# A change to a kernel

A Trainium2 kernel in raw Bass. Each change is traced through the code before it is run; then its result is given, and at the end why.

## The inputs

From the reference program:

~~~python
D_MODEL = 2048
BATCH = 1
SEQ = 256
DEPTH = 1
N_DIFF_HEADS = 8
DIFF_QK_DIM = 64
DIFF_V_DIM = 2 * DIFF_QK_DIM
N_DSA_HEADS = 8
DSA_HEAD_DIM = 128
N_IDX_HEADS = 16
IDX_DIM = 64
INDEX_TOPK = 256
D_FF = ((8 * D_MODEL // 3 + 255) // 256) * 256
ROPE_THETA = 500000.0
ROPE_FRACTION = 4
Q_BLOCK = 128
ADA_CHUNKS = 6
RMS_EPS = 1e-6
DIFF_Q = N_DIFF_HEADS * 2 * DIFF_QK_DIM
DIFF_K = N_DIFF_HEADS * 2 * DIFF_QK_DIM
DIFF_V = N_DIFF_HEADS * DIFF_V_DIM
DSA_Q = N_DSA_HEADS * DSA_HEAD_DIM
DSA_K = DSA_HEAD_DIM
DSA_V = DSA_HEAD_DIM
IDX_Q = N_IDX_HEADS * IDX_DIM
IDX_K = IDX_DIM
IDX_W = N_IDX_HEADS
PROJ_SIZES = (DIFF_Q, DIFF_K, DIFF_V, DSA_Q, DSA_K, DSA_V, IDX_Q, IDX_K, IDX_W)
PROJ_TOTAL = sum(PROJ_SIZES)
MIX_WIDTH = DIFF_V + N_DSA_HEADS * DSA_HEAD_DIM
GRID_W = 64
N_META = 16
EPS = 1e-6
NEG_INF = -1e30
NA_HEADS = 8
NA_HEAD_DIM = 128
NA_WIN_ROWS = 8
NA_WIN_COLS = 16
NA_COL_BLOCK = 16
NA_KEY_COLS = NA_COL_BLOCK + NA_WIN_COLS
MLA_HEADS = 8
MLA_Q_RANK = 512
def setup_inputs(seed=0):
    out = dict(first_inputs(seed))
    for name, value in second_inputs(seed + 1).items():
        if name != "x":
            out[name + "_2"] = value
    return out
def setup_inputs(seed=0):
    import zlib
    import numpy as np
    out = dict(_drawn_inputs(seed))
    spreads = {}
    factors = {'g_ffn_post': 3.429,
     'lambda_q1': 8.0,
     'na_q_g_2': 3.783,
     'na_k_g_2': 3.006,
     'na_meta_bias_2': 11.905,
     'mla_cq_g_2': 4.405,
     'mla_q_g_2': 4.319,
     'mla_k_g_2': 4.763,
     'conv_b_2': 30.433,
     'na_rpb_2': 5.655,
     'na_out_g_2': 2.758,
     'mla_out_g_2': 2.79,
     'ffn_norm_g_2': 4.083}
    for name, (base, spread) in spreads.items():
        noise = np.random.default_rng([zlib.crc32(name.encode()), seed]).standard_normal(out[name].shape)
        drawn = base * np.exp(spread * noise) if base else spread * noise
        out[name] = __import__('jax').numpy.asarray(drawn.astype(out[name].dtype))
    for name, factor in factors.items():
        out[name] = (out[name] * factor).astype(out[name].dtype)
    return out
~~~

## The kernel

This version passes the check below. Parts that the changes do not touch are left out, as marked.

~~~python
from contextlib import ExitStack
import numpy as np
import concourse.bass as bass
from concourse import mybir
F32 = mybir.dt.float32
F32R = mybir.dt.float32r
I32 = mybir.dt.int32
ALU = mybir.AluOpType
ACT = mybir.ActivationFunctionType
P = 128
T = 256
TM = 272
TQ = 258
KC = 16
FC = 44
NEG = -1.0e30
USED = -3.0e38
BIG = 3.0e38
TILE = 1024
SHIFT_A, SCALE_A, GATE_A, SHIFT_F, SCALE_F, GATE_F = range(0, 96, 16)
# ... lines 21 to 39 left out
VECS = [("b_ada", 96), ("g_attn_pre", 16), ("g_attn_post", 16), ("g_ffn_pre", 16), ("g_ffn_post", 16),
# ... lines 41 to 48 left out
COFF = {}
# ... lines 50 to 52 left out
RPB_ROW = 160
def spread(main, extra, share=1.0):
    out, done = [], 0
    for i, m in enumerate(main):
# ... lines 57 to 59 left out
        done = max(done, upto)
# ... lines 61 to 101 left out
class Engine:
    def __init__(self, sem):
        self.sem, self.n, self.queue, self.seen = sem, 0, [], {}
    def put(self, fn, after=(), signal=True):
        waits = {}
        for sem, value in flat(after):
            if value > self.seen.get(sem.num, 0):
                self.seen[sem.num] = value
                waits[sem.num] = (sem, value)
        if signal:
            self.n += 1
        self.queue.append((fn, list(waits.values()), signal))
        return (self.sem, self.n) if signal else None
    def emit(self, engine):
        for fn, waits, signal in self.queue:
            for sem, value in waits:
                engine.wait_ge(sem, value)
            ins = fn(engine)
            if signal:
                ins.then_inc(self.sem, 1)
class Ring:
    def __init__(self, items, free=None):
        self.items, self.i = items, 0
        self.free = free if free is not None else {k: [] for k in range(len(items))}
    def take(self):
        k = self.i
        self.i = (k + 1) % len(self.items)
        after = self.free[k]
        assert after is not None, "buffer still in use"
        self.free[k] = None
# ... lines 132 to 142 stand in the diff
    LIMIT = 229344
    at = [BASE]
    seq = [0]
# ... lines 146 to 170 left out
    V = Engine(sem("dve"))
    A = Engine(sem("act"))
    G = Engine(sem("pool"))
    PE = Engine(sem("pe"))
    SP = Engine(None)
    dma_sems = {}
    def f32(ap):
        return ap.bitcast(F32)
    def load(dst, src, name, engine=None, after=()):
        s = dma_sems[name] = sem(name)
        e = engine or SP
        e.put(lambda q: q.dma_start(dst, src).then_inc(s, 16), after, signal=False)
        return (s, 16)
    def act(o, i, fn, after=(), **kw):
        return A.put(lambda e: e.activation(o, i, fn, **kw), after)
    def tt(o, a, b, op, after=(), eng=None):
        return (eng or V).put(lambda e: e.tensor_tensor(o, a, b, op), after)
    def ts(o, a, s0, s1, op0, op1=None, after=(), eng=None, **kw):
# ... lines 189 to 191 left out
    def stt(o, a, s, b, op0, op1, after=()):
        return V.put(lambda e: e.scalar_tensor_tensor(out=o, in0=a, scalar=s, in1=b, op0=op0, op1=op1), after)
    def ttr(o, a, b, scale, init, op0, op1, acc, after=()):
        return V.put(lambda e: e.tensor_tensor_reduce(o, a, b, scale, init, op0, op1, acc), after)
    def mm(o, w, x, start, stop, after=(), signal=False):
        return PE.put(lambda e: e.matmul(o, w, x, start=start, stop=stop, skip_group_check=True), after, signal)
    def tr(o, i, after=(), signal=False):
        k = i.shape[0]
# ... lines 200 to 208 stand in the diff
    whi = keep([P, RW, TILE], F32R, "whi")
    wlo = keep([P, RW, TILE], F32R, "wlo")
    cst = keep([P, NCONST], F32, "cst")
# ... lines 212 to 215 left out
    mul = keep([P, 4, 16], F32, "mul")
# ... lines 217 to 222 left out
    swap = cst[:, COFF["swap"]:COFF["swap"] + 128]
    causal = cst[:, COFF["causal"]:COFF["causal"] + 256]
# ... lines 225 to 229 left out
    def v_(name, i=0, n=1):
        return vec[:, VOFF[name] + i:VOFF[name] + i + n]
# ... lines 232 to 236 left out
        def take(self):
            b = self.ids[self.i % len(self.ids)]
            self.i += 1
            after = bank_free[b]
            assert after is not None, f"bank {b} in use"
            bank_free[b] = None
            return b, ps[b], after
    def give(b, *tokens):
        bank_free[b] = list(tokens)
    HID = R0 + 33024
    TMP = HID + 90112
    NTMP = LIMIT - TMP
    hidh = place([P, FC, T], F32R, HID, "hidh")
# ... lines 250 to 252 left out
    stage_sem = [sem(f"stage{i}") for i in range(RS)]
# ... lines 254 to 258 left out
    def stream_dma():
        while st["dma"] < len(plan) and st["dma"] - st["done"] < RS:
            t = st["dma"]
            s = t % RS
            SP.put(lambda q, t=t, s=s: q.dma_start(stage[:, s, :], wst[t]).then_inc(stage_sem[s], 16),
# ... lines 264 to 298 left out
    def later(n, fn):
        pending.append([n, fn])
    def tick():
        due = []
        for p in pending:
            p[0] -= 1
            if p[0] <= 0:
                due.append(p)
        for p in due:
            pending.remove(p)
            p[1]()
    def drain():
        while pending:
            tick()
    def gemm(count, banks, moving, width, done):
        acc = {}
        for _ in range(count):
# ... lines 316 to 322 stand in the diff
                if first:
                    b, bank, free = banks.take()
                    acc[key] = [b, bank, 0, gemm_n(mat)]
# ... lines 326 to 334 left out
                o = bank[:, 0:w]
                mm(o, wh, xh[:, 0:w], first, False, [hi_tok, tok, free])
                mm(o, wh, xl[:, 0:w], False, False)
# ... lines 338 to 352 stand in the diff
    def gemm_n(mat):
        return halves.get(mat, KCHUNKS[mat])
    def run(main, sides=(), rate=1.0):
        live = list(sides)
        credit = 0.0
        for _ in main:
# ... lines 359 to 375 left out
    def rms(o, src, n, after, bias=None):
# ... lines 377 to 399 left out
    extra = [HID + 45056 + 4096 * i for i in range(3)]
    part = [place([P, 2, 512], F32, slot[g], f"part{g}") for g in range(11)]
    xr = place([P, KC, T], F32, HID + 57344, "xr")
    mxh = place([P, 8, T], F32R, HID + 57344, "mxh")
# ... lines 404 to 407 left out
    mdh = place([P, 8, T], F32R, R0, "mdh")
    mdl = place([P, 8, T], F32R, R0 + 8192, "mdl")
    cb_load = load(cb[:, :], bass.AP(cvec.tensor, 0, [[0, P], [1, 2048]]), "ld_c")
    vec_load = load(vec[:, :], vecs, "ld_vec")
# ... lines 412 to 420 left out
    meta_load = load(X[:, :, T:TM], metaT, "ld_meta", A)
# ... lines 422 to 440 left out
    for dst, quarter in ((sinT, 0.0), (cosT, 0.25)):
# ... lines 442 to 444 left out
        for c in (C1, C2, C3):
            t = ts(r2, kk, -c, None, ALU.mult, None, [t], G)
            t = tt(rr, src, r2, ALU.add, [t], G)
            src = rr
        if quarter:
            t = ts(rr, rr, H1, H2, ALU.add, ALU.add, [t], G)
# ... lines 451 to 456 stand in the diff
    for kc in range(KC):
        s = act(xsq[kc % 4], X[:, kc, 0:T], ACT.Square, [x_load[kc // 4], sq_free[kc % 4]])
        t = mm(bank[:, 0:T], ones[:, :], xsq[kc % 4], kc == 0, kc == KC - 1, [s, ones_tok], signal=True)
# ... lines 460 to 463 left out
    for kc in range(KC):
# ... lines 465 to 485 left out
    def make_h(k0, k1):
        n = k1 - k0
        tsh = mod_chunks(SHIFT_A + k0, n)
        tsc = gain(mul[:, 0, k0:k1], SCALE_A + k0, n, v_("g_attn_pre", k0, n), True)
        for kc in range(k0, k1):
# ... lines 491 to 499 left out
    def project():
        pump()
        make_h(*PASSES[0])
        for pi, (k0, k1) in enumerate(PASSES):
            lastp = pi == len(PASSES) - 1
            for g in range(11):
# ... lines 506 to 509 left out
                last = None
                for kp in range(k0 // 2, k1 // 2):
                    (what, g_, kp_), k, hi_tok, lo_tok = next_tile()
                    assert (what, g_, kp_) == ("x", g, kp)
                    for i in range(2):
# ... lines 515 to 517 left out
                        for tb in range(2):
# ... lines 519 to 524 left out
                            last = mm(o, hl[:, kc, c], wh, False, en, signal=(i == 1)) or last
# ... lines 526 to 554 left out
    ab = Banks([3, 4, 5, 6, 7])
# ... lines 556 to 561 left out
        x1 = v[:, :, :, 0:half]
        x2 = v[:, :, :, half:2 * half]
# ... lines 564 to 575 left out
        b, bank, free = ab.take()
# ... lines 577 to 588 left out
    m1 = place([P, KC, T], F32, slot[0], "m1")
# ... lines 590 to 658 left out
    def lock(pipe, n):
        for t in range(n + len(pipe) - 1):
            for s in range(len(pipe) - 1, -1, -1):
                i = t - s
                if 0 <= i < n:
                    r = pipe[s](i)
                    if r is not None:
                        yield from r
            yield
    def indexer():
        while not ("ik" in T_ and len(T_.get("iq1", [])) == 2):
            yield
        last = {}
        for p in range(8):
# ... lines 673 to 688 left out
            for h in range(2):
                for qb, n, buf, e in work:
                    dst = sc[:, 128 * qb:128 * qb + n]
# ... lines 692 to 724 left out
    def transposed_p(E, after, key):
        b, bank, free = ab.take()
        for i in range(3):
            t = tr(bank[:, P * i:P * i + P], E[:, (0, 128, 256)[i]:(0, 128, 256)[i] + P], [after, free], signal=(i == 2))
        r, buf, fr = ptring.take()
        e = act(buf[:, :], bank[:, 0:384], ACT.Copy, [t, fr])
        give(b, e)
        return t, r, buf, e
    def weighted_v(v0, v1, buf, after):
        b, bank, free = ab.take()
# ... lines 735 to 737 left out
    dsa = {}
    mix_tok = {}
    SD = float(128 ** -0.5)
    def dsa_steps():
        while not ("M" in T_ and len(T_.get("sq1", [])) == 2):
            yield
        def s0(h):
# ... lines 745 to 750 left out
            r, E, fr = ering.take()
# ... lines 752 to 760 left out
            dsa[h] = dict(r=r, E=E, es=es, c=c)
        def s1(h):
            d = dsa[h]
            E, c = d["E"], d["c"]
            t = V.put(lambda e: e.reciprocal(stat[:, c:c + 2], stat[:, c + 2:c + 4]), [d["es"]])
# ... lines 766 to 772 stand in the diff
            d = dsa[h]
            b, bank, t = weighted_v(part[IKS][:, 0, 256:384], part[IKS][:, 1, 256:384], d["buf"], [d["e"], fin[IKS]])
            ptring.give(d["pr"], t)
            T_["dsa_pv"] = t
            a = act(mxh[:, h, :], bank[:, 0:256], ACT.Copy, [t, h_tok[15], xr_done()])
# ... lines 778 to 784 stand in the diff
    def diff_steps():
        while not (len(T_.get("dq0", [])) == 2 and ("kz", 3) in T_ and 15 in mix_tok and PROJECTED):
            yield
        now = [(V.sem, V.n), (A.sem, A.n), (PE.sem, PE.n), (G.sem, G.n)]
# ... lines 789 to 791 left out
        def s0(h):
# ... lines 793 to 802 left out
            r, E, fr = ering.take()
# ... lines 804 to 817 left out
        def s1(h):
            d = diff[h]
            E, c = d["E"], d["c"]
            t = V.put(lambda e: e.reciprocal(stat[:, c:c + 4], stat[:, c + 4:c + 8]), [d["es"]])
            u = ts(stat[:, c + 1:c + 4:2], stat[:, c + 1:c + 4:2], nlam, None, ALU.mult, None, [t, lam_tok])
            ns = []
            for qb in range(2):
                ns.append(ts(E[:, 0, seg[qb]], E[:, 0, seg[qb]], stat[:, c + 2 * qb:c + 2 * qb + 1], None, ALU.mult, None, [t]))
# ... lines 826 to 832 stand in the diff
            d = diff[h]
            g = DV0 if h < 4 else DV1
            c0 = 128 * (h % 4)
            b, bank, t = weighted_v(part[g][:, 0, c0:c0 + 128], part[g][:, 1, c0:c0 + 128], d["buf"], [d["e"], fin[g]])
# ... lines 837 to 843 left out
        def s3(h):
# ... lines 845 to 848 left out
            rk, R, fr = rring.take()
# ... lines 850 to 852 left out
            t = stt(f[:, :], d["o"][:, :], gdiff, R[:, :], ALU.mult, ALU.mult, [e, d["a2"], fr, gdiff_tok])
            oring.give(d["ro"], t)
            rring.give(rk, t)
            a = act(mdh[:, h, :], f[:, :], ACT.Copy, [t, PROJECTED])
# ... lines 857 to 863 stand in the diff
    PROJECTED.append((PE.sem, PE.n))
    n = 0
    while 15 not in mix_tok:
        for s in list(sides):
            if next(s, "end") == "end":
                sides.remove(s)
# ... lines 870 to 876 stand in the diff
    phase = {"half": 0}
    def o_moving(mat, kc):
        return (mxh[:, kc - 8, :], mxl[:, kc - 8, :], mix_tok[kc]) if kc >= 8 else (mdh[:, kc, :], mdl[:, kc, :], mix_tok[kc])
    o_free = [T_["dsa_pv"], T_["dsa_pe"], turned[SQ1]]
    def o_first(mat, fb, b, bank, tok):
        t = act(m1[:, fb, :], bank[:, 0:T], ACT.Copy, [tok, o_free])
        give(b, t)
# ... lines 884 to 890 stand in the diff
    zr = Ring([F([P, TQ], F32, "z") for _ in range(2)])
    ur = Ring([F([P, T], F32, "u") for _ in range(2)])
    hr = Ring([F([P, T], F32, "hf") for _ in range(2)])
    cr = Ring([F([P, T], F32, "c") for _ in range(1)])
    Rm = zr.items[0]
    guard1 = [(V.sem, V.n), (A.sem, A.n), (PE.sem, PE.n), (G.sem, G.n)]
# ... lines 897 to 900 left out
    def square_in(src, n, after, first):
        if first:
            t = act(ssum[:, 0:n], src, ACT.Square, [after, acc_tok[0]])
            acc_tok[0] = [t]
            return t
        k, buf, fr = sqf.take()
        s = act(buf[:, 0:n], src, ACT.Square, [after, fr])
        t = tt(ssum[:, 0:n], ssum[:, 0:n], buf[:, 0:n], ALU.add, [s, acc_tok[0]], G)
        sqf.give(k, t)
        acc_tok[0] = [t]
        return s
    def rms_of_sum(o, n, after, div=2048):
        b, bank, free = ab.take()
        t = mm(bank[:, 0:n], ones[:, :], ssum[:, 0:n], True, True, [free, acc_tok[0]], signal=True)
        acc_tok[0] = [acc_tok[0], t]
        a, e = rms(o[:, 0:n], bank[:, 0:n], div, [t, after])
        give(b, a)
        return e
    acc_tok[0] = list(guard1)
    def o_second(mat, fb, b, bank, tok):
        t = tt(m1[:, fb, :], bank[:, 0:T], m1[:, fb, :], ALU.add, [tok, m_tok[fb]])
        give(b, t)
        m_tok[fb] = [t, square_in(m1[:, fb, :], T, [t], fb == 0)]
    for _ in gemm(16, gb, o_moving, lambda m, f: T, o_second):
# ... lines 925 to 931 stand in the diff
    y_tok = {}
    def add_residual(m, kc, s, R, Rtok, after):
        k, buf, fr = hr.take()
        t = stt(buf[:, 0:T], m[:, kc, :], s, R[:, 0:T], ALU.mult, ALU.mult, [Rtok, after, fr])
        t = tt(X[:, kc, 0:T], X[:, kc, 0:T], buf[:, 0:T], ALU.add, [t, x_tok[kc]])
        hr.give(k, t)
        x_tok[kc] = [t]
        return t
    def operand(yh, yl, kc, n, s, after):
        a = act(yh[:, kc, 0:n], X[:, kc, 0:n], ACT.Copy, [x_tok[kc], after], scale=s)
        l = stt(yl[:, kc, 0:n], X[:, kc, 0:n], s, f32(yh[:, kc, 0:n]), ALU.mult, ALU.subtract, [x_tok[kc], after, a])
        y_tok[kc] = [a, l]
    gate_tok = gain(mul[:, 1, :], GATE_A, 16, v_("g_attn_post", 0, 16), False)
    rm_tok = rms_of_sum(Rm, T, [])
    tsh = mod_chunks(SHIFT_F, 16)
    tsc = gain(mul[:, 2, :], SCALE_F, 16, v_("g_ffn_pre", 0, 16), True)
    y_guard = [(PE.sem, PE.n)]
    th, tl = [], []
# ... lines 950 to 963 stand in the diff
    hid_free = [m_tok[k] for k in range(KC)] + [x_tok[15]]
    def glu_done(conv):
        gate_done = {}
        def done(mat, fb, b, bank, tok):
# ... lines 968 to 1004 left out
            def rest():
                l = tt(hidl[:, fb, :], h[:, :], f32(hidh[:, fb, :]), ALU.subtract, [a, hid_free])
                hr.give(hk, l)
                hid_tok[fb] = [a, l]
# ... lines 1009 to 1021 stand in the diff
        s = square_in(bank[:, 0:T], T, [tok], fb == 0)
# ... lines 1023 to 1028 stand in the diff
    drain()
    rm_tok = rms_of_sum(Rm, T, [zr.free[0]])
    rm_users = []
    B2 = Region(R0)
    B2.at = R0 + 16384
# ... lines 1034 to 1046 stand in the diff
    kn = RA([P, 8, TM], F32, "kn")
    qn = RA([P, 8, TQ], F32, "qn")
    vm = RA([P, 3, 1024], F32, "vm")
    cs2 = RA([P, 2, TM], F32, "cs2")
    kpr = RA([P, TM], F32, "kpr")
    mb2 = RA([P, 8, TD], F32, "mb2")
    outa = place([P, 8, TQ], F32, R0, "outa")
    RB = Region(HID + 34816, TMP)
    krz = RB([P, 8, TM], F32, "krz")
    qr = RB([P, 4, TQ], F32, "qr")
# ... lines 1057 to 1064 left out
    mbl = place([P, 8, TQ], F32R, b_at + 8256, "mbl")
    naq = [RB([P, TQ], F32, "naq") for _ in range(3)]
    nak = [RB([P, TM], F32, "nak") for _ in range(3)]
    nav = [RB([P, 3, P], F32, "nav") for _ in range(3)]
# ... lines 1069 to 1077 stand in the diff
    rhr = Ring([RC([P, TM], F32, "rh") for _ in range(2)])
    mah = place([P, 8, TQ], F32R, HID, "mah")
    mal = place([P, 8, TQ], F32R, HID + 8256, "mal")
    for ring in (bt, tz, er2, em, tmpr, pt2, rhr):
        for k in ring.free:
# ... lines 1083 to 1092 stand in the diff
    SM = float(192 ** -0.5)
    tz_sem = [sem(f"tz{i}") for i in range(2)]
    def bias_load(h):
        k, Z, fr = tz.take()
        toks = []
        for a in range(2):
            src = bass.AP(rpb.tensor, (h * 15 + 4 + a) * RPB_ROW + 16, [[1, 64], [RPB_ROW, 6], [1, 64]])
            SP.put(lambda q, a=a, src=src: q.dma_start(Z[64 * a:64 * a + 64, :, :], src).then_inc(tz_sem[a], 16), fr, signal=False)
            toks.append((tz_sem[a], 16 * (h + 1)))
        return k, Z, toks
# ... lines 1103 to 1109 stand in the diff
        k, B, fr = bt.take()
        mask = namask.unsqueeze(1).to_broadcast([P, 4, 64])
        toks = []
# ... lines 1113 to 1118 left out
    def head_rms(sq, n, after, div):
        b, bank, free = ab.take()
        t = mm(bank[:, 0:n], ones[:, :], sq[:, 0:n], True, True, [free, after], signal=True)
        k, R, fr = rhr.take()
# ... lines 1123 to 1138 stand in the diff
        if fb < CKV:
            i = fb - CQ
            t = tt(cq[:, i, :], bank[:, 0:TQ], R2[:, 0:TQ], ALU.mult, [tok, r2_tok, guard2])
# ... lines 1142 to 1144 left out
            if i == 3:
                def f():
                    k, R, fr = rhr.take()
                    e = rms_of_sum(R, TQ, [fr], 512)
                    last = []
                    for i in range(4):
                        t = stt(cq[:, i, :], cq[:, i, :], v_("mla_cq_g_2", i), R[:, 0:TQ], ALU.mult, ALU.mult, [e, B_["cq", i]])
                        a = act(cqh[:, i, :], cq[:, i, :], ACT.Copy, [t, guard2])
                        l = tt(cql[:, i, :], cq[:, i, :], f32(cqh[:, i, :]), ALU.subtract, [t, a])
                        B_["cqn", i] = [a, l]
                        last.append(t)
                    rhr.give(k, last)
                later(2, f)
        elif fb < KPE:
# ... lines 1159 to 1163 left out
            if i == 1:
                def f():
                    k, R, fr = rhr.take()
                    e = rms_of_sum(R, TM, [fr], 256)
                    last = []
                    for i in range(2):
                        t = stt(ckv[:, i, :], ckv[:, i, :], v_("mla_ckv_g_2", i), R[:, :], ALU.mult, ALU.mult, [e, B_["ckv", i]])
                        a = act(ckh[:, i, :], ckv[:, i, :], ACT.Copy, [t, guard2])
                        l = tt(ckl[:, i, :], ckv[:, i, :], f32(ckh[:, i, :]), ALU.subtract, [t, a])
                        B_["ckn", i] = [a, l]
                        last.append(t)
                    rhr.give(k, last)
                later(1, f)
        else:
            t = tt(kpr[:, :], bank[:, 0:TM], R2[:, :], ALU.mult, [tok, r2_tok, guard2])
            give(b, t)
            s = act(kpsq[:, :], kpr[:, :], ACT.Square, [t, guard2])
# ... lines 1181 to 1200 stand in the diff
    def q_done(mat, fb, b, bank, tok):
        p, r = divmod(fb, 3)
        if r == 0:
            t = ts(qr[:, p, :], bank[:, 0:TQ], v_("mq_r"), None, ALU.mult, None, [tok, guard2])
            k, s, fr = tmpr.take()
# ... lines 1206 to 1214 stand in the diff
        give(b, t)
        k, sq, fr = sqf.take()
        a = act(sq[:, 0:TQ], qn[:, h, :], ACT.Square, [t, fr])
# ... lines 1218 to 1223 left out
        def f():
            k2, R, t3, e = head_rms(sq, TQ, [t2], 192)
            sqf.give(k, t3)
            u = stt(qn[:, h, :], qn[:, h, :], v_("mq_n"), R[:, 0:TQ], ALU.mult, ALU.mult, [e])
            w = tt(qr[half, p, :], qr[half, p, :], R[half, 0:TQ], ALU.mult, [e, B_["qr", p]])
            rhr.give(k2, u, w)
            B_["q", h] = [u, w]
        later(1, f)
    def k_done(mat, fb, b, bank, tok):
        h, r = divmod(fb, 2)
        if r == 0:
# ... lines 1235 to 1241 left out
            def f():
                k2, R, t3, e = head_rms(sq, TM, [t2], 192)
                sqf.give(k, t3)
                u = stt(kn[:, h, :], kn[:, h, :], v_("mk_n"), R[:, :], ALU.mult, ALU.mult, [e])
                w = tt(krz[half, h, :], kpr[half, :], R[half, :], ALU.mult, [e, B_["kpr"], zero2])
                rhr.give(k2, u, w)
                B_["k", h] = [u, w]
# ... lines 1249 to 1253 left out
        def f():
            c = slice(P * h, P * h + P)
            p, e = values(v, t, vm[:, 0:2, c], vm[0:16, 2, c])
            tmpr.give(k, p)
            B_["v", h] = e
        later(1, f)
    def values(v, after, dst, dst_meta):
        b, bank, free = ab.take()
# ... lines 1262 to 1270 left out
    def ck_moving(mat, kc):
        return ckh[:, kc, :], ckl[:, kc, :], B_["ckn", kc]
    for _ in gemm(6, gb, cq_moving, lambda m, f: TQ, q_done):
        pass
# ... lines 1275 to 1286 stand in the diff
                p = tr(bank[:, T * kc + P * qb:T * kc + P * qb + P], E[:, qb, P * kc:P * kc + P], [free, ns[qb]],
                       signal=(kc == 1 and qb == 1))
        b2, bank2, free2 = ab.take()
        for qb in range(2):
            tr(bank2[0:TD, P * qb:P * qb + P], E[:, qb, T:TM], [free2])
        full = mk.stop > TD
        if full:
            for kc in range(2):
                tr(bank2[:, T + kc:T + kc + 1], M[0:1, P * kc:P * kc + P], [ns[2]])
            p2 = tr(bank2[0:TD, T + 2:T + 3], M[0:1, T:TM], signal=True)
        else:
            p2 = tr(bank2[0:TD, T + 2:T + 3], M[0:1, 0:TD], [ns[2]], signal=True)
        er2.give(d["er"], p2)
        em.give(d["emk"], p2)
        r, buf, fr = pt2.take()
        es = [act(buf[:, 0:2, 0:T], bank[:, :].rearrange("p (k q) -> p k q", k=2), ACT.Copy, [p, fr, zero2])]
        give(b, es[0])
        es.append(act(buf[0:TD, 2, 0:T], bank2[0:TD, 0:T], ACT.Copy, [p2, fr, zero2]))
        es.append(act(buf[0:TD, 2, T:T + 1], bank2[0:TD, T + 2:T + 3], ACT.Copy, [p2]))
        if full:
            es.append(act(buf[:, 0:2, T:T + 1], bank2[:, T:T + 2].unsqueeze(2), ACT.Copy, [p2]))
        give(b2, es[1:])
        d.update(pr=r, buf=buf, ps=es)
    def out_of(d, dst, after, first):
        b, bank, p = d["ob"]
# ... lines 1312 to 1315 left out
    mla, na = {}, {}
    def exps(d):
        E, M, c, mk, vs = d["E"], d["M"], d["c"], d["mk"], d["vs"]
# ... lines 1319 to 1323 left out
    def mla_steps():
        def s0(h):
            while not all((k, h) in B_ for k in ("q", "k", "v")):
                yield
            er, E, fr = er2.take()
            emk, M, fr2 = em.take()
            c = 8 * (h % 4)
            vs = []
            for i, q in enumerate((slice(0, P), slice(P, T), slice(T, T + 1))):
# ... lines 1333 to 1336 left out
                dst = M[0:1, :] if i == 2 else E[:, i, :]
                f2 = fr2 if i == 2 else fr
                v = ts(dst, bank[0:m, 0:TM], -SM, None, ALU.mult, ALU.min, [p, f2], accum_out=stat[0:m, c + i:c + i + 1])
                give(b, v)
                vs.append(v)
# ... lines 1342 to 1348 stand in the diff
            for kc in range(3):
                p = mm(bank[:, 0:TQ], vm[:, kc, P * h:P * h + P], d["buf"][:, kc, :], kc == 0, kc == 2,
                       [free, d["ps"], B_["v", h]], signal=(kc == 2))
# ... lines 1352 to 1358 stand in the diff
        yield
        for h in range(8):
            t = stt(qn[:, h, :], qn[:, h, :], v_("mla_out_g_2", h), R[:, 0:TQ], ALU.mult, ALU.mult, [e, B_["outb", h]])
            a = act(mbh[:, h, :], qn[:, h, :], ACT.Copy, [t, kv_done_pe])
# ... lines 1363 to 1368 left out
    def na_done(mat, fb, b, bank, tok):
# ... lines 1370 to 1376 left out
        if kind < 2:
            dst = (naq, nak)[kind][k]
# ... lines 1379 to 1382 left out
            def f():
                k2, R, t3, e = head_rms(sq, n, [a], 128)
                sqf.give(sk, t3)
                g = naq_gain if kind == 0 else v_("na_k_g_2")
                u = stt(dst[:, :], dst[:, :], g, R[:, 0:n], ALU.mult, ALU.mult, [e, ng_tok])
                rhr.give(k2, u)
                B_["naqk"[0:2] + str(kind), h] = u
# ... lines 1390 to 1395 left out
        def f():
            p, e = values(v, [t, fr], nav[k][:, 0:2, :], nav[k][0:TD, 2, :])
            tmpr.give(tk, p)
            B_["nav", h] = e
        later(1, f)
    def na_steps():
        def s0(h):
# ... lines 1403 to 1406 left out
            er, E, fr = er2.take()
            emk, M, fr2 = em.take()
            c = 8 * (h % 4)
            vs = []
            for i, q in enumerate((slice(0, P), slice(P, T), slice(T, T + 1))):
# ... lines 1412 to 1421 left out
                give(b, v)
                vs.append(v)
            bt.give(bk, vs)
# ... lines 1425 to 1431 stand in the diff
            b, bank, free = ab.take()
            mm(bank[:, 0:TQ], nav[k][:, 2, :], d["buf"][:, 2, :], True, False, [free, d["ps"], B_["nav", h]])
            for kc in range(2):
                p = mm(bank[:, 0:T], nav[k][:, kc, :], d["buf"][:, kc, 0:T], False, kc == 1, signal=(kc == 1))
            pt2.give(d["pr"], p)
# ... lines 1437 to 1443 stand in the diff
        yield
        for h in range(8):
            t = stt(outa[:, h, :], outa[:, h, :], v_("na_out_g_2", h), R[:, 0:TQ], ALU.mult, ALU.mult, [e, B_["outa", h]])
            a = act(mah[:, h, :], outa[:, h, :], ACT.Copy, [t, in2_pe])
# ... lines 1448 to 1465 left out
        for _ in main:
# ... lines 1467 to 1472 left out
    tz.free[0] = [guard2, B_["kpsq_used"]]
    B_["tz", 0] = bias_load(0)
    run_with(gemm(48, gb, g_moving, in2_width, na_done), 0.8)
# ... lines 1476 to 1482 stand in the diff
    def out_first(mat, fb, b, bank, tok):
        t = tt(X[:, fb, 0:TQ], bank[:, 0:TQ], X[:, fb, 0:TQ], ALU.add, [tok, x_tok[fb]])
        give(b, t)
        x_tok[fb] = [t]
    run_with(gemm(16, gb, mix_moving, lambda m, f: TQ, out_first), 1.0)
    n = 0
    while sides:
        step_sides()
# ... lines 1491 to 1497 stand in the diff
            ring.free[k] = list(guard3)
    def out_second(mat, fb, b, bank, tok):
        t = tt(X[:, fb, 0:TQ], bank[:, 0:TQ], X[:, fb, 0:TQ], ALU.add, [tok, x_tok[fb]])
        give(b, t)
        x_tok[fb] = [t]
        operand(yh, yl, fb, TQ, v_("ffn_norm_g_2", fb), [guard3])
        square_in(X[:, fb, 0:TQ], TQ, [t], fb == 0)
# ... lines 1505 to 1511 stand in the diff
    ab = Banks([4, 5, 6, 7])
    hid_free = [(PE.sem, PE.n), (A.sem, A.n)]
# ... lines 1514 to 1520 stand in the diff
    ocount = [0] * 4
    def last_done(mat, fb, b, bank, tok):
        k = fb % 4
# ... lines 1524 to 1526 left out
        SP.put(lambda q: q.dma_start(out[:, fb, :], o[:, :]).then_inc(s, 16), [t], signal=False)
        ocount[k] += 16
        ofree[k] = [(s, ocount[k])]
    for _ in gemm(88, gb, hid_moving, lambda m, f: T, last_done):
# ... lines 1531 to 1538 stand in the diff
            SP.emit(e)
            for s, v in out_sems:
                e.wait_ge(s, v)
        @block.tensor
# ... lines 1543 to 1553 left out
def layout(inputs):
# ... lines 1555 to 1561 left out
    mq, mk = g["mla_q_g_2"][0], g["mla_k_g_2"][0]
    vec = {"conv_w_2": conv, "mq_n": mq[:n, None], "mk_n": mk[:n, None],
           "mq_r": np.concatenate([mq[n:], mq[n:]])[:, None], "mk_r": np.concatenate([mk[n:], mk[n:]])[:, None]}
    vecs = np.concatenate([vec[k] if k in vec else part(k) for k, _ in VECS], axis=1)
# ... lines 1566 to 1579 left out
    wst = np.zeros((len(plan), P, TILE), np.float32)
# ... lines 1581 to 1596 left out
    rpb = np.zeros((8, 15, RPB_ROW), np.float32)
    rpb[:, :, 64:95] = g["na_rpb_2"][0]
    mb = g["na_meta_bias_2"][0]
    mbias = np.concatenate([mb[:, 15:], mb[:, :15]], axis=1)
    ident = np.eye(P, dtype=np.float32)
    swap = np.zeros((P, P), np.float32)
# ... lines 1603 to 1607 left out
    causal = np.concatenate([np.zeros((P, P)), np.where(k <= q, 0.0, NEG)], axis=1)
# ... lines 1609 to 1614 left out
    consts = np.concatenate([ident, swap, causal, namask, freq], axis=1).astype(np.float32)
# ... lines 1616 to 1618 left out
    rope2 = np.stack([np.cos(angle), np.sin(angle)], axis=1).astype(np.float32)
# ... lines 1620 to 1623 left out
def kernel(**inputs):
# ... lines 1625 to 1628 left out
    args = [nc.dram_tensor(k, a.shape, mybir.dt.from_np(a.dtype), kind="ExternalInput").ap() for k, a in arrays.items()]
    args.append(nc.dram_tensor("out_0", (P, KC, T), F32, kind="ExternalOutput").ap())
# ... lines 1631 to 1634 left out
~~~

## The check

Each version is built for the chip and then run in the instruction-level simulator with its race detector on. The run must end, and the outputs must be finite and agree with the reference within bounds. A version can fail by a data race, a semaphore race, a deadlock, NaN or inf, wrong values, a read of memory that it has not written, or a refusal by the build. The simulator fills memory that was never written with NaN and refuses most reads of bytes that still belong to an earlier tile.

## Change 1, to the kernel above

~~~diff
--- before.py
+++ after.py
@@ -132,11 +132,11 @@
         return k, self.items[k], after
     def give(self, k, *tokens):
         self.free[k] = list(tokens)
-def build(nc, wst, xT, metaT, vecs, consts, rope2, rev, cvec, positions, lambdas, rpb, mbias, out, debug=None):
+def build(nc, wst, xT, metaT, vecs, consts, rope2, rev, cvec, positions, lambdas, rpb, mbias, out):
     ctx = ExitStack()
     with ctx:
-        _build(nc, ctx, wst, xT, metaT, vecs, consts, rope2, rev, cvec, positions, lambdas, rpb, mbias, out, debug)
-def _build(nc, ctx, wst, xT, metaT, vecs, consts, rope2, rev, cvec, positions, lambdas, rpb, mbias, out, debug):
+        _build(nc, ctx, wst, xT, metaT, vecs, consts, rope2, rev, cvec, positions, lambdas, rpb, mbias, out)
+def _build(nc, ctx, wst, xT, metaT, vecs, consts, rope2, rev, cvec, positions, lambdas, rpb, mbias, out):
     def sem(name):
         return ctx.enter_context(nc.semaphore(name))
     BASE = 16512
@@ -200,9 +200,8 @@
         return PE.put(lambda e: e.transpose(o, i, ident[0:k, 0:k]), after, signal)
     def memset(ap, v, after=(), eng=None):
         return (eng or G).put(lambda e: e.memset(ap, v), after)
-    def dump(name, ap, after):
-        if debug is not None:
-            debug(nc, name, ap, after, SP, sem)
+    def table(name):
+        A.put(lambda e: e.preload_act_table_set(name), signal=False)
     X = keep([P, KC, TM], F32, "x")
     RS, RW = 5, 4
     stage = keep([P, RS, TILE], F32, "stage")
@@ -316,7 +315,7 @@
             (what, blks), k, hi_tok, lo_tok = next_tile()
             assert what == "b"
             last = None
-            finished = []
+            ticked = False
             for i, (mat, kc, fb) in enumerate(blks):
                 key = (mat, fb)
                 first = key not in acc
@@ -338,15 +337,14 @@
                 sig = end or i == len(blks) - 1
                 last = mm(o, wl, xh[:, 0:w], False, end, [lo_tok], signal=sig) or last
                 if end:
-                    finished.append((mat, fb, b, bank, last))
                     del acc[key]
-                    if i < len(blks) - 1:
-                        mat_, fb_, b_, bank_, tok_ = finished.pop()
-                        done(mat_, fb_, b_, bank_, tok_)
+                    if not ticked:
+                        tick()
+                        ticked = True
+                    done(mat, fb, b, bank, last)
+            if not ticked:
+                tick()
             tile_used(k, last)
-            for f in finished:
-                done(*f)
-            tick()
             yield
         assert not acc
     halves = {}
@@ -451,6 +449,7 @@
         t = ts(rr, rr, PI, -PI, ALU.min, ALU.max, [t], G)
         trig = act(dst[:, :, :], rr, ACT.Sin, [t])
     trig_tok = trig
+    table("natural_log_exp_and_others")
     xsq = [rl[i][:, 256 * j:256 * j + 256] for i in range(2) for j in range(2)]
     sq_free = [[] for _ in range(4)]
     b, bank, free = 0, ps[0], []
@@ -766,7 +765,10 @@
             ns = []
             for qb in range(2):
                 ns.append(ts(E[:, 0, seg[qb]], E[:, 0, seg[qb]], stat[:, c + qb:c + qb + 1], None, ALU.mult, None, [t]))
-            t, r, buf, e = transposed_p(E[:, 0, :], ns, h)
+            d["ns"] = ns
+        def turn_p(h):
+            d = dsa[h]
+            t, r, buf, e = transposed_p(d["E"][:, 0, :], d["ns"], h)
             ering.give(d["r"], t)
             d.update(pr=r, buf=buf, e=e)
         def s2(h):
@@ -778,7 +780,7 @@
             l = tt(mxl[:, h, :], bank[:, 0:256], f32(mxh[:, h, :]), ALU.subtract, [a])
             give(b, l)
             mix_tok[8 + h] = [a, l]
-        yield from lock([s0, s1, s2], 8)
+        yield from lock([s0, s1, turn_p, s2], 8)
     def xr_done():
         return [h_tok[k] for k in range(KC)]
     diff = {}
@@ -826,7 +828,10 @@
             for qb in range(2):
                 ns[qb] = stt(E[:, 0, seg[qb]], E[:, 1, seg[qb]], stat[:, c + 2 * qb + 1:c + 2 * qb + 2], E[:, 0, seg[qb]],
                              ALU.mult, ALU.add, [u, ns[qb]])
-            t, r, buf, e = transposed_p(E[:, 0, :], ns, h)
+            d["ns"] = ns
+        def turn_p(h):
+            d = diff[h]
+            t, r, buf, e = transposed_p(d["E"][:, 0, :], d["ns"], h)
             ering.give(d["r"], t)
             d.update(pr=r, buf=buf, e=e)
         def s2(h):
@@ -857,7 +862,7 @@
             l = tt(mdl[:, h, :], f[:, :], f32(mdh[:, h, :]), ALU.subtract, [t, a, PROJECTED])
             fring.give(fk, l)
             mix_tok[h] = [a, l]
-        yield from lock([s0, s1, s2, s3], 8)
+        yield from lock([s0, s1, turn_p, s2, s3], 8)
     PROJECTED = []
     sides = [prep(), indexer(), dsa_steps(), diff_steps()]
     sides = run(project(), sides, 1.0)
@@ -870,7 +875,6 @@
         tick()
         n += 1
         assert n < 500
-    dump("mxh", mxh, [mix_tok[8 + h] for h in range(8)])
     R2 = place([P, TM], F32, LIMIT - 1088, "R2")
     halves["o"] = 8
     m_tok = {}
@@ -884,7 +888,6 @@
         m_tok[fb] = t
     sides = run(gemm(16, gb, o_moving, lambda m, f: T, o_first), sides, 1.5)
     finish(sides)
-    dump("mdh", mdh, [mix_tok[h] for h in range(8)])
     F = Region(TMP, LIMIT - 1088)
     sqf = Ring([F([P, TM], F32, "sqf") for _ in range(2)])
     ssum = F([P, TM], F32, "ssum")
@@ -925,7 +928,6 @@
         pass
     halves.clear()
     drain()
-    dump("m1", m1, m_tok[15])
     yh = place([P, KC, TQ], F32R, R0, "yh")
     yl = place([P, KC, TQ], F32R, R0 + 16512, "yl")
     x_tok = {kc: [x_load[kc // 4], meta_load] for kc in range(KC)}
@@ -950,14 +952,30 @@
     for c in range(T, TQ):
         th.append(act(yh[:, :, c], mod[:, SHIFT_F:SHIFT_F + 16], ACT.Copy, [tsh, y_guard]))
         tl.append(tt(yl[:, :, c], mod[:, SHIFT_F:SHIFT_F + 16], f32(yh[:, :, c]), ALU.subtract, [tsh, th, y_guard]))
-    for kc in range(KC):
-        add_residual(m1, kc, mul[:, 1, kc:kc + 1], Rm, [rm_tok, gate_tok], m_tok[kc])
-        operand(yh, yl, kc, T, mul[:, 2, kc:kc + 1], [tsc, y_guard])
-        y_tok[kc] += [th, tl]
-        square_in(X[:, kc, 0:T], T, x_tok[kc], kc == 0)
-    zr.free[0] = [x_tok[15]]
-    r2_tok = rms_of_sum(R2, T, guard1)
-    dump("x1", X, [x_tok[k] for k in range(KC)])
+    def residual_chunks(m, s_of, R, Rtok, gain_of, after, yh, yl, n, extra):
+        lows = []
+        for kc in range(KC):
+            add_residual(m, kc, s_of(kc), R, [Rtok], m_tok[kc])
+            if lows:
+                lows.pop()()
+            g = gain_of(kc)
+            a = act(yh[:, kc, 0:n], X[:, kc, 0:n], ACT.Copy, [x_tok[kc], after], scale=g)
+            square_in(X[:, kc, 0:n], n, [x_tok[kc], meta_load], kc == 0)
+            def low(kc=kc, g=g, a=a):
+                l = stt(yl[:, kc, 0:n], X[:, kc, 0:n], g, f32(yh[:, kc, 0:n]), ALU.mult, ALU.subtract, [x_tok[kc], after, a])
+                y_tok[kc] = [a, l, extra]
+            lows.append(low)
+            if kc == KC - 1:
+                lows.pop()()
+            yield
+    chunks = residual_chunks(m1, lambda kc: mul[:, 1, kc:kc + 1], Rm, [rm_tok, gate_tok], lambda kc: mul[:, 2, kc:kc + 1],
+                             [tsc, y_guard], yh, yl, T, [th, tl])
+    def ahead(kc, n):
+        while min(kc + n, KC - 1) not in y_tok:
+            next(chunks)
+    def all_chunks():
+        for _ in chunks:
+            pass
     gb4 = Banks([0, 1, 2, 3])
     ab = Banks([4, 5, 6, 7])
     hid_tok = {}
@@ -1009,13 +1027,22 @@
             later(1, rest)
         return done
     def y_moving(mat, kc):
+        ahead(kc, 2)
         return yh[:, kc, :], yl[:, kc, :], y_tok[kc]
     def hid_moving(mat, kc):
         return hidh[:, kc, :], hidl[:, kc, :], hid_tok[kc]
-    for _ in gemm(176, gb4, y_moving, lambda m, f: TQ, glu_done(False)):
-        pass
+    def after_first(gen, n, fn):
+        for i, _ in enumerate(gen):
+            if i == n:
+                fn()
+    def ffn1_norm():
+        nonlocal r2_tok
+        all_chunks()
+        zr.free[0] = [x_tok[15]]
+        r2_tok = rms_of_sum(R2, T, guard1)
+        table("silu_and_others")
+    after_first(gemm(176, gb4, y_moving, lambda m, f: TQ, glu_done(False)), 6, ffn1_norm)
     drain()
-    dump("hid1", hidh, [hid_tok[k] for k in range(FC)])
     m2 = place([P, KC, T], F32, R0, "m2")
     y_free = [(PE.sem, PE.n)]
     def down_done(mat, fb, b, bank, tok):
@@ -1023,6 +1050,7 @@
         t = act(m2[:, fb, :], bank[:, 0:T], ACT.Copy, [tok, y_free])
         give(b, s, t)
         m_tok[fb] = [t]
+    table("natural_log_exp_and_others")
     gate_tok = gain(mul[:, 3, :], GATE_F, 16, v_("g_ffn_post", 0, 16), False)
     for _ in gemm(88, gb, hid_moving, lambda m, f: T, down_done):
         pass
@@ -1034,13 +1062,11 @@
     gh = place([P, KC, TM], F32R, HID, "gh")
     gl = place([P, KC, TM], F32R, HID + 17408, "gl")
     hid_used = [(PE.sem, PE.n)]
-    for kc in range(KC):
-        add_residual(m2, kc, mul[:, 3, kc:kc + 1], Rm, [rm_tok, gate_tok], m_tok[kc])
-        operand(gh, gl, kc, TM, v_("mix_norm_g_2", kc), [hid_used, vec_load, meta_load])
-        square_in(X[:, kc, :], TM, [x_tok[kc], meta_load], kc == 0)
-    zr.free[0] = [x_tok[15]]
-    r2_tok = rms_of_sum(R2, TM, [hid_tok[FC - 1]])
-    dump("x2", X, [x_tok[k] for k in range(KC)])
+    y_tok.clear()
+    chunks = residual_chunks(m2, lambda kc: mul[:, 3, kc:kc + 1], Rm, [rm_tok, gate_tok], lambda kc: v_("mix_norm_g_2", kc),
+                             [hid_used, vec_load, meta_load], gh, gl, TM, [])
+    next(chunks)
+    next(chunks)
     TD = TM - T
     guard2 = [(V.sem, V.n), (A.sem, A.n), (PE.sem, PE.n), (G.sem, G.n)]
     RA = Region(R0, R0 + 33024)
@@ -1069,9 +1095,9 @@
     bt = Ring([RB([P, 2, TM], F32, "bt")])
     kpsq = place([P, TM], F32, RB.at, "kpsq")
     tz = Ring([RB([P, 6, 64], F32, "tz")])
-    revt = RB([P, P], F32, "revt")
+    revt = causal[:, 0:P]
     er2 = Ring([RB([P, 2, TM], F32, "er2") for _ in range(2)])
-    em = Ring([RB([P, TM], F32, "em")])
+    em = Ring([RB([P, TM], F32, "em") for _ in range(2)])
     tmpr = Ring([RB([P, TM], F32, "tmp") for _ in range(2)])
     RC = Region(TMP + 3 * 1088, LIMIT - 1088)
     pt2 = Ring([RC([P, 3, TQ], F32, "pt2") for _ in range(2)])
@@ -1083,10 +1109,9 @@
             ring.free[k] = list(guard2)
     nar = Ring([0, 1, 2], {k: list(guard2) for k in range(3)})
     zero2 = [memset(krz[:, :, :], 0.0, guard2), memset(vm[:, 2, :], 0.0, guard2)]
-    zero2 += [memset(b[:, :, :], 0.0, guard2) for b in pt2.items]
     zero2 += [memset(b[:, 2, :], 0.0, guard2) for b in nav]
     cs_load = load(cs2[:, :, :], rope2, "ld_rope2", after=guard2)
-    rev_load = load(revt[:, :], rev, "ld_rev", after=guard2)
+    rev_load = load(revt, rev, "ld_rev", after=guard2)
     mb_load = load(mb2[:, :, :], bass.AP(mbias.tensor, 0, [[0, P], [1, 8 * TD]]), "ld_mb", after=guard2)
     naq_gain = small[:, 3:4]
     ng_tok = ts(naq_gain, v_("na_q_g_2"), float(128 ** -0.5), None, ALU.mult, None, [vec_load], G)
@@ -1103,7 +1128,7 @@
     def bias_tile(h):
         zk, Z, ztok = B_["tz", h]
         b, bank, free = ab.take()
-        p = mm(bank[:, 0:384], revt[:, :], Z[:, :, :].rearrange("p j c -> p (j c)"), True, True, [free, ztok, rev_load], signal=True)
+        p = mm(bank[:, 0:384], revt, Z[:, :, :].rearrange("p j c -> p (j c)"), True, True, [free, ztok, rev_load], signal=True)
         tz.give(zk, p)
         if h + 1 < 8:
             B_["tz", h + 1] = bias_load(h + 1)
@@ -1123,16 +1148,18 @@
         a, e = rms(R[:, 0:n], bank[:, 0:n], div, [t, fr])
         give(b, a)
         return k, R, t, e
-    def rotate2(dst, n, after):
+    def rotate2(dst, n, after, then):
         k, a, fr = tmpr.take()
         t = tt(a[:, 0:n], dst, cs2[:, 1, 0:n], ALU.mult, [after, fr, cs_load], G)
         u = tt(dst, dst, cs2[:, 0, 0:n], ALU.mult, [after, t, cs_load], G)
-        b, bank, free = ab.take()
-        p = mm(bank[:, 0:n], swap, a[:, 0:n], True, True, [free, t], signal=True)
-        tmpr.give(k, p)
-        r = tt(dst, bank[:, 0:n], dst, ALU.add, [p, u])
-        give(b, r)
-        return r
+        def f():
+            b, bank, free = ab.take()
+            p = mm(bank[:, 0:n], swap, a[:, 0:n], True, True, [free, t], signal=True)
+            tmpr.give(k, p)
+            r = tt(dst, bank[:, 0:n], dst, ALU.add, [p, u])
+            give(b, r)
+            then(r)
+        later(1, f)
     B_ = {}
     gains = {"mixed": [vec_load]}
     def cq_done(mat, fb, b, bank, tok):
@@ -1181,20 +1208,21 @@
             s = ts(kpsq[:, :], kpsq[:, :], 0.5, None, ALU.mult, None, [s], G)
             B_["kpsq"] = s
             t = ts(kpr[:, :], kpr[:, :], v_("mk_r"), None, ALU.mult, None, [t, s])
-            def f():
-                B_["kpr"] = rotate2(kpr[:, :], TM, [t])
-            later(1, f)
+            rotate2(kpr[:, :], TM, [t], lambda r: B_.update({"kpr": r}))
     def g_moving(mat, kc):
+        ahead(kc, 2)
         return gh[:, kc, :], gl[:, kc, :], y_tok[kc]
     def in2_width(mat, fb):
         return TQ if fb < KA or CQ <= fb < CKV else TM
     def chain(mat, fb, b, bank, tok):
         cq_done(mat, fb, b, bank, tok)
-    def first_then(n):
-        for x in gemm(8, gb4, g_moving, in2_width, chain):
-            yield x
-    for _ in first_then(8):
-        pass
+    def in2_norm():
+        nonlocal r2_tok
+        all_chunks()
+        zr.free[0] = [x_tok[15]]
+        zero2.extend(memset(b[:, :, :], 0.0, [guard2, x_tok[15], y_tok[15]]) for b in pt2.items)
+        r2_tok = rms_of_sum(R2, TM, [hid_tok[FC - 1]])
+    after_first(gemm(8, gb4, g_moving, in2_width, chain), 6, in2_norm)
     ab = Banks([3, 4, 5, 6, 7])
     for _ in gemm(6, gb, g_moving, in2_width, chain):
         pass
@@ -1206,9 +1234,7 @@
             a = act(s[:, 0:TQ], bank[:, 0:TQ], ACT.Square, [t, fr])
             give(b, a)
             B_["sqr", p] = (k, s, a)
-            def f():
-                B_["qr", p] = rotate2(qr[:, p, :], TQ, [t])
-            later(1, f)
+            rotate2(qr[:, p, :], TQ, [t], lambda r: B_.update({("qr", p): r}))
             return
         h = 2 * p + r - 1
         t = V.put(lambda e: e.tensor_copy(qn[:, h, :], bank[:, 0:TQ]), [tok, guard2])
@@ -1275,12 +1301,15 @@
     for _ in gemm(4, gb, ck_moving, lambda m, f: TM, k_done):
         pass
     kv_done_pe = [(PE.sem, PE.n)]
-    def softmax_rest(h, d):
+    def normalise(d):
         E, M, c, mk = d["E"], d["M"], d["c"], d["mk"]
         t = V.put(lambda e: e.reciprocal(stat[:, c:c + 2], stat[:, c + 3:c + 5]), [d["es"][0:2]])
         t2 = V.put(lambda e: e.reciprocal(stat[0:1, c + 2:c + 3], stat[0:1, c + 5:c + 6]), [d["es"][2]])
         ns = [ts(E[:, qb, :], E[:, qb, :], stat[:, c + qb:c + qb + 1], None, ALU.mult, None, [t]) for qb in range(2)]
         ns.append(ts(M[0:1, mk], M[0:1, mk], stat[0:1, c + 2:c + 3], None, ALU.mult, None, [t2]))
+        d["ns"] = ns
+    def turn_p2(d):
+        E, M, mk, ns = d["E"], d["M"], d["mk"], d["ns"]
         b, bank, free = ab.take()
         for kc in range(2):
             for qb in range(2):
@@ -1342,7 +1371,9 @@
             d = mla[h] = dict(E=E, M=M, c=c, mk=slice(0, TM), vs=vs, er=er, emk=emk)
             exps(d)
         def s1(h):
-            softmax_rest(h, mla[h])
+            normalise(mla[h])
+        def s1b(h):
+            turn_p2(mla[h])
         def s2(h):
             d = mla[h]
             b, bank, free = ab.take()
@@ -1352,7 +1383,7 @@
             pt2.give(d["pr"], p)
             d["ob"] = (b, bank, p)
             B_["outb", h] = out_of(d, qn[:, h, :], [p], h == 0)
-        yield from lock([s0, s1, s2], 8)
+        yield from lock([s0, s1, s1b, s2], 8)
         yield
         k, R, fr = rhr.take()
         e = rms_of_sum(R, TQ, [fr], 1024)
@@ -1425,7 +1456,9 @@
             d = na[h] = dict(E=E, M=M, c=c, mk=slice(0, TD), vs=vs, er=er, emk=emk)
             exps(d)
         def s1(h):
-            softmax_rest(h, na[h])
+            normalise(na[h])
+        def s1b(h):
+            turn_p2(na[h])
         def s2(h):
             d = na[h]
             k, _ = B_["na", h]
@@ -1437,7 +1470,7 @@
             nar.give(k, p)
             d["ob"] = (b, bank, p)
             B_["outa", h] = out_of(d, outa[:, h, :], [B_["outb", 7]], h == 0)
-        yield from lock([s0, s1, s2], 8)
+        yield from lock([s0, s1, s1b, s2], 8)
         yield
         k, R, fr = rhr.take()
         e = rms_of_sum(R, TQ, [fr], 1024)
@@ -1476,7 +1509,6 @@
     in2_pe.append((PE.sem, PE.n))
     drain()
     force(lambda: "mla" in B_)
-    dump("outb", qn, [B_["mix", 8 + h] for h in range(8)])
     halves["out2"] = 8
     def mix_moving(mat, kc):
         return (mbh[:, kc - 8, :], mbl[:, kc - 8, :], B_["mix", kc]) if kc >= 8 else (mah[:, kc, :], mal[:, kc, :], B_["mix", kc])
@@ -1491,7 +1523,6 @@
         tick()
         n += 1
         assert n < 500
-    dump("outa", outa, [B_["mix", h] for h in range(8)])
     guard3 = [(V.sem, V.n), (A.sem, A.n), (PE.sem, PE.n), (G.sem, G.n)]
     for ring in (zr, ur, hr, cr):
         for k in ring.free:
@@ -1505,7 +1536,7 @@
     run_with(gemm(16, gb, mix_moving, lambda m, f: TQ, out_second), 1.0)
     halves.clear()
     r2_tok = rms_of_sum(R2, TQ, [B_["r2_used"]])
-    dump("h1", X, [x_tok[k] for k in range(KC)])
+    table("silu_and_others")
     for i in range(2):
         zt = memset(zr.items[i][:, TQ - 1:TQ], 0.0, guard3)
         zr.free[i] = [guard3, zt]
@@ -1514,7 +1545,6 @@
     for _ in gemm(176, gb4, y_moving, lambda m, f: TQ if m == "gate2" else T, glu_done(True)):
         pass
     drain()
-    dump("hid2", hidh, [hid_tok[k] for k in range(FC)])
     oring2 = [ur.items[0], ur.items[1], hr.items[0], hr.items[1]]
     ofree = [ur.free[0], ur.free[1], hr.free[0], hr.free[1]]
     osem = [sem(f"out{i}") for i in range(4)]
@@ -1531,8 +1561,6 @@
         pass
     assert not st["ready"] and st["done"] == len(plan)
     out_sems = [(osem[k], ocount[k]) for k in range(4)]
-    if debug is not None:
-        out_sems += debug.sems
     with nc.Block() as block:
         @block.sync
         def _(e):
~~~

### Trace

1. Hunks in order.
 - `build`/`_build` lose `debug`; `dump` goes; `table(name)` adds an unsignalled ScalarE table preload.
 - `gemm`: one `tick()` per tile, before the tile's first `done`; every `done` now runs before `tile_used`.
 - `table(...)` in four places.
 - `dsa_steps`, `diff_steps`: `turn_p` becomes its own stage, so `ering` is held one step longer.
 - Residual loops become the generator `residual_chunks`, pulled by `ahead(kc, 2)`; `hr`, `Rm`, `ssum`, `X`, `yh/yl`, `gh/gl`, `y_tok`.
 - `ffn1_norm`, `in2_norm` run after the 7th tile; `guard2` is taken after two chunks only; the `pt2` memset moves.
 - `revt` becomes `causal[:, 0:P]`; `em` has two buffers.
 - `rotate2` issues its GpSimd half at once and the rest by `later(1)`.
 - `softmax_rest` splits into `normalise` and `turn_p2`.

2. `gemm` timing. Before, the tile's `done`s ran and then `tick()`; now `tick()` runs and then the `done`s. The set of `done`s between two ticks is the same, so ring occupancy between ticks is the same. The change is that `later(1)` work of a gemm's last tile runs in the next gemm or `drain()`. The `ckv` function then fires in tile 0 of the q gemm at the latest. `"ckn"` is first looked up in `ck_moving`, after six q tiles. `cqn` uses `later(2)` from tile 7 of the 8-tile gemm, and six ticks follow before `cq_moving`. `B_["kpsq_used"]` is set in lines left out; the printed part of `k_done`'s `f` does not touch `kpsq`. `tile_used(k, last)` still gets a signalled token, since the last block has `sig` true.

3. Dsa and diff stages. `lock` runs stages last to first: at t=5, `s2(2)`, `turn_p(3)`, `s1(4)`, `s0(5)`. `turn_p(3)` gives E before `s0(5)` takes one, leaving E of 4 and 5 live: two buffers are needed. The size of `ering` is in a line left out, so nothing is concluded. `ptring` is taken in `turn_p(3)` and given at the start of the next step, one live as before. `stat` columns are consumed in `s1`, before the next `s0`. `diff_steps` waits for `15 in mix_tok`, so dsa has been issued in full.

4. `residual_chunks`, first use. Trip 0: residual, `a`, square; `low` is stored. Trip 1: residual 1, then `low(0)` sets `y_tok[0]`. Trip 15 runs `low(14)` and `low(15)` before its yield. For kc=0, `ahead` pulls until 2 is in `y_tok`, which is four trips; for kc=13 it needs 15. Does it run past the generator's end? No: `min(kc + n, KC - 1)` caps at 15, and trip 15 sets that before yielding. Later `y_moving` calls find all 16 keys, refilled after `y_tok.clear()`.

5. Are `r2_tok` and `R2` set before the first `done`? `nonlocal r2_tok` binds, because `_build` still assigns it after `out_second`. The plan order is left out. The counts fit groups of as many outputs as banks: 8 tiles × 8 blocks = 64 = 4 × 16 on `gb4`, and 48 = 3 × 16 on `gb`. Then 7 tiles end at block 55, kc 13, where all chunks exist, and the first ends come in tile 7, after the norm. `hr` is also free of gated buffers while `add_residual` takes it.

6. `hid_free` now captures `x_tok[15]` before chunk 15 exists. Could a write of `hidh` overtake the VectorE reads of `m1`? The `done` waits on `tok` from PE, whose matmuls waited on `y_tok[15]`, holding `l`, a VectorE token issued after every `stt` read of `m1`. ScalarE/VectorE queues are strict FIFO as the Trainium skill's PSUM page states, and that token counts completed increments. The order holds through PE.

7. `guard2` is weaker: chunks 2..15 still read `m2`, `hr`, `Rm`. `RA` from R0: `kn` 8704 bytes, `qn` to 16960, `vm` to 29248, `cs2` to 31424, `kpr` to 32512, `mb2` to 33024. `m2` is R0..R0+16384, so of these only `kn` and `qn` overlay it. They are written in `q_done`/`k_done` on tokens of gemms that follow the whole `g_moving` gemm, hence after all `m2` reads. The immediate writes (`vm[:, 2, :]`, `cs2`, `mb2`) lie above 16384, over old `yl` bytes whose PE readers `guard2` covers. `RB` starts at HID+34816, just past `gl`, which ends there.

8. `RC` starts at TMP+3264. There `zr` ends at 5376, `ur` at 7424, `hr` at 9472, `cr` at 10496. `pt2` covers 3264..9464, so it overlays `Rm` and both `hr` buffers. An early memset would corrupt the residual. It is now issued in `in2_norm` with `[guard2, x_tok[15], y_tok[15]]`; `x_tok[15]` is the VectorE add after the last read of `Rm` and `hr`. `zero2` is extended in place, and `turn_p2` reads the same list. `rhr` starts at 9472, where `hr` ends.

9. Space in `RB`: 90112−34816 = 55296 bytes. Known: `krz` 8704, `qr` 4128, `naq` 3168, `nak` 3264, `nav` 4608, `bt` 2176, `tz` 1536, `er2` 4352, `em` 2176, `tmp` 2176, together 36288. Lines 1057–1064 are left out, so no total is formed; the growth is 1088−512 = 576. If they hold `cq`, `ckv` and their high and low parts at TQ and TM widths, that is 18912, giving 55200, which fits.

10. `revt` in `causal`: the DMA waits `guard2`, after all causal attention work; `bias_tile` waits `rev_load`. The bytes stay inside `cst`. The printed later code reads `swap` and `namask`, not `causal`.

11. `rotate2` in `q_done`: the r=0 block takes one `tmpr` for squares and one for `a`, so both are held. With four kc an output, ends are at blocks 3 and 7 (tile 0) and 11 and 15 (tile 1). Tile 1's tick runs before its first `done`, so `f` gives `a` back; the square buffer's give is among lines 1218–1223. The `rotate2` `f` is registered before the head `f`s, so `B_["qr", p]` exists when they run. GpSimd touches SBUF only; PE output goes to VectorE.

12. Mla and na: `er2` and `em` have E of t−1 and t live, two each, which both rings hold. `pt2` has one live. `nar` has three heads; `s2(h-3)` now needs `s0(h-1)` first. Head h ends at tile 6h+5, and head h−1's deferred work ran at the next tick, so `s0(h-1)` has its data. `em`'s second buffer is written at row 0 before the transposes of row 0.

13. Queue cycles: weight splits for a slot follow `tile_used`, while chunks for a tile are issued in its moving call, earlier. VectorE work for chunks depends on `Rm` and `m_tok`, not on that tile. No cycle closes.

14. The riskiest new access is the overlay of `pt2` on `Rm` and `hr` with a weak `guard2`; `memset(b[:, :, :], 0.0, [guard2, x_tok[15], y_tok[15]])` closes it. The remaining doubt is `ering`'s size and the plan order, both unprinted. Nothing printed fails, so the forecast is a pass.

Verdict before the run: it passes the check (chance of passing: 82 in 100).

### Result

The version passed the check.

## Why change 1 passed

A near version failed with a data race:

~~~text
RaceCondition: Single-core race (core 0)
WRITE(pt2_132_180) without proper synchronization with prior op READ(z_85_133) which is DVE instruction #1435, but this WRITE is only synchronized with DVE instructions through #1431.
[cut]
~~~

From that version to this one (the hunks that bear on the fault; 11 others are left out):

~~~diff
--- before.py
+++ after.py
@@ -1117,5 +1110,4 @@
     nar = Ring([0, 1, 2], {k: list(guard2) for k in range(3)})
     zero2 = [memset(krz[:, :, :], 0.0, guard2), memset(vm[:, 2, :], 0.0, guard2)]
-    zero2 += [memset(b[:, :, :], 0.0, guard2) for b in pt2.items]
     zero2 += [memset(b[:, 2, :], 0.0, guard2) for b in nav]
     cs_load = load(cs2[:, :, :], rope2, "ld_rope2", after=guard2)
@@ -1229,4 +1221,5 @@
         all_chunks()
         zr.free[0] = [x_tok[15]]
+        zero2.extend(memset(b[:, :, :], 0.0, [guard2, x_tok[15], y_tok[15]]) for b in pt2.items)
         r2_tok = rms_of_sum(R2, TM, [hid_tok[FC - 1]])
     after_first(gemm(8, gb4, g_moving, in2_width, chain), 6, in2_norm)
~~~

`pt2` lies over buffers that the residual still uses. `RC` starts at `TMP + 3 * 1088`, so two `pt2` buffers of 3096 bytes, each padded to 3104, cover offsets 3264 to 9464 from `TMP`. `Rm`, which is `zr.items[0]`, starts at 3264, and both `hr` buffers lie at 7424 to 9472. `guard2` is now taken after two `next(chunks)`, so chunks 2 to 15 read `Rm` and `hr` later than that guard.

The near version kept `zero2 += [memset(b[:, :, :], 0.0, guard2) for b in pt2.items]`. Its message names a write of `pt2_132_180` against a VectorE read of `z_85_133`: instruction #1435, with synchronization only through #1431. If #1431 is the end of `guard2`, the next four VectorE instructions are chunk 2's `stt` and add, `low(1)`, and chunk 3's `stt`, which reads `Rm`; that match is likely.

This version issues the memsets in `in2_norm`, after `all_chunks()`, with `[guard2, x_tok[15], y_tok[15]]`. `x_tok[15]` is the last residual add, on the same in-order VectorE queue as every read of `Rm` by the residual.

The rule comes from the message and code: a GpSimd write over reused bytes that another compute engine reads needs a wait that covers every earlier reader. The original kernel took `guard2` after its whole residual loop, which protected the old memset.

The trace in hindsight. Step 8 decided it. Its "the VectorE add after the last read of Rm and `hr`" is false for `hr`: that add itself makes the last `hr` read, and its token covers it.

Step 2's "ring occupancy between ticks is the same" is false at the yield. `later(1)` work formerly fired in the tile's closing `tick()`, before `yield`; now side steps run while those buffers are still held.

Steps 3, 5 and 9 leaned on left-out lines: the size of `ering`, the plan order and the contents of `RB`. The pass settles that the build fits and no ring assertion fires. It says nothing about the chip.

To carry over. When a loop becomes a generator pulled later, check each guard taken before it is exhausted: writes over buffers that its remaining trips read need tokens that cover those reads, such as ones from its last trip or, as in step 6, ones that follow them through PE.
